# A change to a kernel

A Trainium2 kernel in raw Bass. Each change is traced through the code before it is run; then its result is given, and at the end why.

## The inputs

From the reference program:

~~~python
D_MODEL = 1024
BATCH = 1
SEQ = 256
DEPTH = 2
N_EVEN = (DEPTH + 1) // 2
N_ODD = DEPTH // 2
D_FF = 2816
N_MOD = 9
EPS = 1e-6
ATT_HEADS = 4
ATT_QK_DIM = 64
ATT_V_DIM = 2 * ATT_QK_DIM
QK_COLS = ATT_HEADS * 2 * ATT_QK_DIM
ATT_WIDTH = ATT_HEADS * ATT_V_DIM
Q_BLOCK = 128
POOL_WINDOWS = (2, 4, 8, 16)
POOL_GROUPS = len(POOL_WINDOWS)
POOL_WIDTH = D_MODEL // 2
POOL_GROUP_DIM = POOL_WIDTH // POOL_GROUPS
AB_IN_WIDTH = 2 * QK_COLS + ATT_WIDTH + POOL_WIDTH
MIX_WIDTH = ATT_WIDTH + POOL_WIDTH
CONV_WIDTH = D_MODEL
CONV_K = 3
DN_HEADS = 4
DN_HEAD_DIM = 128
DN_KEY_DIM = DN_HEADS * DN_HEAD_DIM
DN_VAL_DIM = DN_HEADS * DN_HEAD_DIM
DN_CONV = 4
DN_CHUNK = 64
CV_CHANNELS = 512
CV_KERNEL = 31
MLA_HEADS = 4
MLA_Q_LORA = 384
MLA_KV_LORA = 256
MLA_NOPE = 128
MLA_ROPE = 64
MLA_V = 128
ATTN_BLOCK = 128
ROPE_THETA = 10000.0
N_BRANCHES = 3
DEEPNORM_ALPHA = (2 * DEPTH) ** 0.25
DEEPNORM_BETA = (8 * DEPTH) ** -0.25
NORM_EPS = 1e-5
D_IN = sum(IN_SIZES)
def setup_inputs(seed=0):
    out = dict(first_inputs(seed))
    for name, value in second_inputs(seed + 1).items():
        if name != "x":
            out[name + "_2"] = value
    return out
def setup_inputs(seed=0):
    import zlib
    import numpy as np
    out = dict(_drawn_inputs(seed))
    spreads = {}
    factors = {'qk_norm_g': 3.956,
     'lambda_q1': 8.0,
     'lambda_q2': 2.885,
     'subln_g': 2.708,
     'b_gate_2': 8.0,
     'dn_a_log_2': 4.011,
     'dn_dt_bias_2': 3.927,
     'dn_norm_w_2': 8.0,
     'cv_glu_b_2': 8.0,
     'cv_dw_b_2': 8.0,
     'cv_ln_g_2': 8.0,
     'cv_ln_b_2': 8.0,
     'cv_b_pw2_2': 8.0,
     'mla_q_norm_w_2': 8.0,
     'mla_w_uq_2': 2.761,
     'mla_kv_norm_w_2': 8.0}
    for name, (base, spread) in spreads.items():
        noise = np.random.default_rng([zlib.crc32(name.encode()), seed]).standard_normal(out[name].shape)
        drawn = base * np.exp(spread * noise) if base else spread * noise
        out[name] = jnp.asarray(drawn.astype(out[name].dtype))
    for name, factor in factors.items():
        out[name] = (out[name] * factor).astype(out[name].dtype)
    return out
~~~

## The kernel

This version passes the check below. Parts that the changes do not touch are left out, as marked.

~~~python
import math
from contextlib import ExitStack
import concourse.bass as bass
from concourse import mybir
F32 = mybir.dt.float32
F32R = mybir.dt.float32r
BF16 = mybir.dt.bfloat16
I32 = mybir.dt.int32
ALU = mybir.AluOpType
ACT = mybir.ActivationFunctionType
AX = mybir.AxisListType.X
ds = bass.ds
P = 128
T = 256
TT = T // P
D = 1024
KT = D // P
DFF = 2816
PAIRS = DFF // 256
# ... lines 20 to 22 left out
QK_DIM = 64
A_EPS = 1e-6
# ... lines 25 to 35 left out
A_CHUNKS = 4 * FFN_CH + A0_CH + A1_CH
# ... lines 37 to 42 left out
MIX_MEM = 12288
def block_kernel(nc, a, out):
    keep = ExitStack()
    with keep:
        def sb(name, shape, dt=F32):
            return keep.enter_context(nc.sbuf_tensor(name, shape, dt))
        def sem(name):
            return keep.enter_context(nc.semaphore(name))
# ... lines 51 to 58 left out
        work = sb("work", [P, KT, T])
        silu_g = sb("silu_g", [P, 2 * T])
        hid = sb("hid", [P, 2 * T])
# ... lines 62 to 64 left out
        ones = sb("ones", [P, P])
        zeros = sb("zeros", [P, 512], BF16)
        diag = sb("diag", [P, 16, P])
        moment = sb("moment", [P, 32])
        rstd = sb("rstd", [P, 32])
        half_neg = sb("half_neg", [P, 32])
        cmask = sb("cmask", [P, T])
        small = sb("small", [P, 16])
        masked = sb("masked", [P, 2, 2, T])
        probs = sb("probs", [P, 2, 2, T])
        weights = sb("weights", [P, T])
# ... lines 76 to 80 left out
        mix_mem = sb("mix_mem", [P, MIX_MEM])
# ... lines 82 to 84 left out
        inv_freq = sb("inv_freq", [64, 3])
        cos_t = sb("cos_t", [64, T])
        sin_t = sb("sin_t", [64, T])
        cols1 = sb("cols1", [P, 106])
# ... lines 89 to 98 left out
        def flat(t):
            names = " ".join(f"d{i}" for i in range(len(t.shape) - 1))
            return t[:].rearrange(f"p {names} -> p ({names})") if len(t.shape) > 2 else t[:]
# ... lines 102 to 126 left out
        lam_prod = carve(2, parts=QK_DIM)
        lam = carve(4)
# ... lines 129 to 131 left out
        v_tok = carve(TT, 512)
        u_in = carve(4, T)
        win = [carve(4, T) for _ in range(2)]
# ... lines 135 to 140 stand in the diff
        qkv = carve(12, T)
# ... lines 142 to 150 left out
        z_act, glu = shaped(flat(masked), (4, T)), shaped(flat(probs), (4, T))
        conv = shaped(flat(diag)[:, 8 * P:16 * P], (4, T))
# ... lines 153 to 165 left out
        q_rope = shaped(flat(out_sb)[0:64, :], (HEADS, T))
        rot_q = shaped(flat(masked)[0:64, :], (HEADS, T))
        rot_k = weights[0:64, :]
        par = flat(out_sb)
        w_kr = shaped(par[:, 0:512], (KT, 64))
# ... lines 171 to 180 stand in the diff
        lo_ready = sem("lo_ready")
# ... lines 182 to 188 left out
        lam_exp = sem("lam_exp")
# ... lines 190 to 198 left out
        squares = sem("squares")
# ... lines 200 to 207 stand in the diff
        gate_read = sem("gate_read")
# ... lines 209 to 233 left out
        lam_done = sem("lam_done")
        lam_mm = sem("lam_mm")
# ... lines 236 to 240 left out
        lay_cols = sem("lay_cols")
# ... lines 242 to 281 left out
        rope_in = sem("rope_in")
        rope_sin = sem("rope_sin")
        rope_pow = sem("rope_pow")
        rope_conv = sem("rope_conv")
# ... lines 286 to 291 left out
        B0 = A_CHUNKS
# ... lines 293 to 308 left out
        def bc(ap, shape):
            return ap.broadcast_to(list(shape))
# ... lines 311 to 318 left out
        def call_x(l, j):
            return 7 + 3 * l + j
        def call_n(l, j):
            return 6 + 3 * l + j
# ... lines 323 to 333 left out
        CB_GATE, CB_GLU, CB_DW, CB_LNG, CB_LNB, CB_PW2, CB_QN, CB_KVN, CB_DN = 48, 72, 80, 84, 88, 92, 100, 103, 105
        block = keep.enter_context(nc.Block())
        @block.sync
        def _(sp):
# ... lines 338 to 352 left out
            def ffn(wg, wu, wd):
                load(cols_of(wg, 0), KT)
                load(cols_of(wu, 0), KT)
                def pair(i):
                    load(cols_of(wg, i * 256 + 256), KT)
                    load(cols_of(wu, i * 256 + 256), KT)
                    load(rows_of(wd, i), 2)
                base = at.turns
                pair(0)
                with sp.Fori(1, PAIRS - 1) as i:
                    at.turns = base + i - 1
                    pair(i)
                    at.n -= 3
                at.turns = base
                at.n += 3 * (PAIRS - 2)
                load(rows_of(wd, PAIRS - 1), 2)
# ... lines 369 to 432 left out
            sp.wait_ge(stored, 16 * TT)
        @block.gpsimd
        def _(pool):
# ... lines 436 to 466 left out
            for j, name in enumerate(("lambda_q1", "lambda_k1", "lambda_q2", "lambda_k2")):
                pool.dma_start(lam_in[:, j:j + 1], a[name].rearrange("o p -> p o")).then_inc(params2_in, 16)
            pool.dma_start(pool_w[:, :, :], a["pool_w"].rearrange("o g c d -> c (o g) d")).then_inc(params2_in, 16)
            def power(call, n, ready=moments, done=rstd_ready):
                pool.wait_ge(ready, call + 1)
# ... lines 472 to 477 stand in the diff
                    g.tensor_tensor(x_lo[:, k, :], whole[:, k, :], x_hi[:, k, :].bitcast(F32), ALU.subtract)\
                        .then_inc(x_lo_ready, 1)
            def ada_group(f):
                grp = group_of(f)
                if grp is None:
# ... lines 483 to 491 left out
            def windows():
                pool.wait_ge(evac, 8)
                for n, width in enumerate(WINDOWS):
# ... lines 495 to 497 left out
                    g.tensor_tensor(dst[:, n:4, half:T], src[:, n:4, half:T], src[:, n:4, 0:T - half], ALU.add)
                    g.tensor_copy(dst[:, n:4, 0:half], src[:, n:4, 0:half])
                    pool.drain()
                    g.tensor_tensor(inv_count[:, n, :], dst[:, n, :], inv_count[:, n, :], ALU.mult)
# ... lines 502 to 526 stand in the diff
            g.memset(rot[:], 0.0)
# ... lines 528 to 552 left out
            g.tensor_copy(inv_freq[:, 1:2], count_b[:])
            pool.drain()
            g.tensor_scalar(inv_freq[:, 1:2], inv_freq[:, 1:2], -1.0 / 32, None, ALU.mult)
            pool.drain()
# ... lines 557 to 562 stand in the diff
            with pool.Fori(0, 2) as l:
                pool.wait_ge(x_lo_ready, l * 24 + 56)
                for name, r0, n in (("ln1_g_2", 0, 8), ("ln1_b_2", 8, 8), ("ln2_g_2", 16, 8), ("ln2_b_2", 24, 8),
                                    ("ln3_g_2", 32, 8), ("ln3_b_2", 40, 8), ("b_gate_2", CB_GATE, 24),
                                    ("cv_glu_b_2", CB_GLU, 8), ("cv_dw_b_2", CB_DW, 4), ("cv_ln_g_2", CB_LNG, 4),
# ... lines 568 to 575 left out
                pool.dma_start(w_ab[:, :, :], w_in[:, :, C_AB:C_AB + 8]).then_inc(lay_small, 16)
# ... lines 577 to 583 stand in the diff
                for sh in range(TAPS):
                    j = TAPS - 1 - sh
                    if sh == 24:
                        head_power(call_h(l, 1), 8)
# ... lines 588 to 598 stand in the diff
                    if sh:
                        for t in (2, 3):
                            g.tensor_tensor(conv[:, t, sh:T], conv[:, t, sh:T], ptmp[:, t - 2, 0:T - sh], ALU.add)
# ... lines 602 to 606 left out
                pool.dma_start(ukv[:, :, :], a["mla_w_ukv_2"][ds(l, 1)].rearrange("o (k p) n -> p (o k) n", p=P))\
# ... lines 608 to 616 stand in the diff
            at = Place()
# ... lines 618 to 627 left out
            def cols_chunk(bank, vh, vl, kt=KT, n=256, waits=None, order=None, first=0):
# ... lines 629 to 632 left out
                for m in range(n // P):
                    dst = ps[:, bank + m // 2, T * (m % 2):T * (m % 2) + T]
                    for i, k in enumerate(order):
                        if m == 0 and waits is not None:
                            waits(i)
                        last = split_mm(dst, h[:, k, m * P:m * P + P], lw[:, k, m * P:m * P + P],
                                        vh[:, first + k, :], vl[:, first + k, :], i == 0, i == kt - 1)
# ... lines 640 to 646 stand in the diff
                lw = w_lo[s][:].rearrange("p (k n) -> p k n", k=2)
                for m in range(KT):
                    for k in range(2):
                        last = split_mm(acc(m), h[:, k, m * P:m * P + P], lw[:, k, m * P:m * P + P],
# ... lines 651 to 658 stand in the diff
                with pe.Fori(0, PAIRS - 1) as i:
                    at.turns = base + i
                    pe.wait_ge(gate_read, f * PAIRS + i + 1)
                    cols_chunk(0, x_hi, x_lo)
                    pe.wait_ge(hid_made, f * PAIRS + i + 1)
                    cols_chunk(1, x_hi, x_lo)
                    down_chunk(f, i)
                    at.n -= 3
                at.turns = base
                at.n += 3 * (PAIRS - 1)
# ... lines 669 to 675 stand in the diff
                for j in range(width):
                    for t in range(KT):
# ... lines 678 to 699 stand in the diff
                    for t in range(TT):
                        c = i * TT + t
                        last = pe.matmul(ps[:, bank, c:c + 1], src[:, i, t * P:t * P + P], ones[:, 0:1],
                                         start=True, stop=True)
                last.then_inc(hd_stats, 1)
            def head_rows(call, n, bank):
                pe.wait_ge(hd_diag, call + 1)
# ... lines 707 to 741 left out
            pe.wait_ge(x_in, 16 * TT)
            for m in range(KT):
                for t in range(TT):
# ... lines 745 to 753 stand in the diff
                    if j >= 3:
# ... lines 755 to 783 left out
                def score(h, b, bank):
                    for j in range(2):
                        part = slice(64 * j, 64 * j + 64)
# ... lines 787 to 797 left out
                order = [4, 5, 6, 7, 0, 1, 2, 3]
# ... lines 799 to 804 stand in the diff
                        pe.wait_ge(c_copied, j)
# ... lines 806 to 819 left out
                at.n += 9
# ... lines 821 to 840 stand in the diff
                evac0 = call_e(l, 0)
# ... lines 842 to 1013 left out
                branch(2, 0)
# ... lines 1015 to 1020 stand in the diff
                def turn_params():
                    pe.wait_ge(lay_rows, l * (17 * 16) + 17 * 16)
# ... lines 1023 to 1035 stand in the diff
                    last = pe.transpose(ps[:, 4 + 2 * t + m // 4, (m % 4) * P:(m % 4) * P + P],
# ... lines 1037 to 1040 left out
        def _(act):
# ... lines 1042 to 1051 left out
            def ahead(n):
                while at.n < min(n, limit[0]):
                    convert()
            def chunk_done(n):
                act.wait_ge(chunk_used, 3 * at.turns + (n + 1))
            def sq(n, call, b=None):
                for m in range(KT):
                    if b is not None and m % 2 == 0:
                        ahead(b + m // 2 + 3)
                    act.wait_ge(x_new, call * 8 + (m + 1))
                    f(work[:, m, :], x[:, m, :], ACT.Square).then_inc(squares, 1)
            def norm_out(n, shift, dst, gain=lambda k: 1.0):
                for k in range(KT):
                    act.wait_ge(scaled, n * 8 + (k + 1))
                    f(x_hi[:, k, :], work[:, k, :], ACT.Identity, bias=shift(k), scale=gain(k))
                    f(dst[:, k, :], work[:, k, :], ACT.Identity, bias=shift(k), scale=gain(k)).then_inc(x_hi_ready, 1)
            def ffn(b, call):
                def first_half(i, g):
                    chunk_done(g)
                    if not (isinstance(i, int) and i == 0):
                        act.wait_ge(hid_made, call * PAIRS + i)
                    f(silu_g[:], ps[:, 0, :], ACT.Silu).then_inc(gate_read, 1)
                def rounded(i):
                    act.wait_ge(hid_made, call * PAIRS + (i + 1))
                    f(hid_hi[:], hid[:].rearrange("p (k n) -> p k n", k=2), ACT.Copy).then_inc(hid_hi_ready, 1)
                ahead(b + 3)
                first_half(0, b)
                ahead(b + 5)
                rounded(0)
                base = at.turns
                with act.Fori(1, PAIRS - 1) as i:
                    at.turns = base + i - 1
                    first_half(i, b + 2)
                    convert()
                    convert()
                    chunk_done(b + 4)
                    rounded(i)
                    convert()
                    at.n -= 3
                at.turns = base
                at.n += 3 * (PAIRS - 2)
                last = b + 2 + 3 * (PAIRS - 2)
                first_half(PAIRS - 1, last)
                ahead(last + 5)
                chunk_done(last + 2)
                rounded(PAIRS - 1)
                ahead(last + 6)
# ... lines 1099 to 1129 left out
            def mix_a0(b):
# ... lines 1131 to 1146 left out
                for i in range(4):
                    src = ps[:, 2 + i // 2, T * (i % 2):T * (i % 2) + T]
                    col = a_cols[:, 49 + i:50 + i]
# ... lines 1150 to 1155 left out
            def mix_a1(b):
                for j in range(4):
# ... lines 1158 to 1160 left out
                        act.wait_ge(cx_read, j)
# ... lines 1162 to 1167 stand in the diff
            norm_out(0, shift_of(0), work)
            ffn(0, 0)
            sq(1, 1)
# ... lines 1171 to 1177 stand in the diff
            ahead(A_FFN[1] + 3)
            norm_out(2, shift_of(2), work)
            ffn(A_FFN[1], 1)
# ... lines 1181 to 1192 left out
            ffn(A_FFN[3], 3)
# ... lines 1194 to 1202 stand in the diff
                    return ps[:, g % 3, :]
# ... lines 1204 to 1224 left out
                for g in range(6):
# ... lines 1226 to 1234 left out
                    if g == 3:
                        act.wait_ge(ab_mm, l + 1)
                        f(ab[:], ps[:, 3, 0:16].rearrange("p (t n) -> p t n", t=TT), ACT.Copy).then_inc(ab_copied, 1)
                        act.wait_ge(kr_mm, l + 1)
                        f(k_rope[:], ps[0:64, 4, 0:T], ACT.Copy).then_inc(ab_copied, 1)
                    if g == 4:
# ... lines 1241 to 1243 left out
                        f(gl[:, 4, 0:4], head_par[:, 0, :], ACT.Exp).then_inc(ab_exp, 1)
# ... lines 1245 to 1294 left out
                f(work[:, 4:8, :], conv[:], ACT.Square).then_inc(hd_sq, 1)
# ... lines 1296 to 1322 left out
            with act.Fori(0, 2) as l:
# ... lines 1324 to 1326 left out
                col = lambda c0: (lambda k: cols1[:, c0 + k:c0 + k + 1])
                ffn(B0, l * 2 + 4)
                sq(call_n(l, 0), call_x(l, 0))
                act.wait_ge(lay_cols, l + 1)
# ... lines 1331 to 1343 left out
        def _(dve):
# ... lines 1345 to 1353 left out
            def ahead(n):
                while at.n < min(n, limit[0]):
                    convert()
# ... lines 1357 to 1360 left out
            def make_diag(n, done):
                v.tensor_tensor(diag[:, 0:n, :], bc(ident[:].unsqueeze(1), (P, n, P)),
                                bc(rstd[:, 0:n].unsqueeze(2), (P, n, P)), ALU.mult).then_inc(done, 1)
            def mean_moments(bank, n, eps, done):
                v.tensor_scalar(small[:, 0:4], ps[:, bank, 0:4], 1.0 / n, None, ALU.mult)
                dve.drain()
                v.tensor_tensor(small[:, 4:6], small[:, 2:4], small[:, 2:4], ALU.mult)
                dve.drain()
                v.tensor_tensor(small[:, 6:8], small[:, 0:2], small[:, 4:6], ALU.subtract)
                dve.drain()
                v.tensor_scalar(moment[:, 0:2], small[:, 6:8], 0.0, eps, ALU.max, ALU.add).then_inc(done, 1)
            def mean_scales():
                v.scalar_tensor_tensor(out=rstd[:, 2:4], in0=small[:, 2:4], scalar=-1.0, in1=rstd[:, 0:2],
                                       op0=ALU.mult, op1=ALU.mult)
# ... lines 1375 to 1400 stand in the diff
                    v.scalar_tensor_tensor(out=x[:, m, :], in0=acc(m), scalar=gate_col[:, n, m:m + 1], in1=x[:, m, :],
                                           op0=ALU.mult, op1=ALU.add).then_inc(x_new, 1)
            def residual_b(scale, call, last):
                for m in range(KT):
                    acc_done(call, m, last)
                    v.scalar_tensor_tensor(out=x[:, m, :], in0=x[:, m, :], scalar=scale, in1=acc(m),
                                           op0=ALU.mult, op1=ALU.add).then_inc(x_new, 1)
# ... lines 1408 to 1414 left out
            def ada_steps(grp, k, js):
# ... lines 1416 to 1418 left out
                for j in js:
# ... lines 1420 to 1428 left out
                    else:
                        v.scalar_tensor_tensor(out=ada_acc[:, j, :], in0=ada_raw[slot], scalar=ck,
                                               in1=ada_acc[:, j, :], op0=ALU.mult, op1=ALU.add).then_inc(ada_used, 1)
# ... lines 1432 to 1445 left out
            def ffn(b, call, grp=None):
                def made(i, g):
                    dve.drain()
                    dve.wait_ge(gate_read, call * PAIRS + (i + 1))
                    chunk_done(g + 1)
                    if not (isinstance(i, int) and i == 0):
                        dve.wait_ge(hid_hi_ready, call * PAIRS + i)
                    v.tensor_tensor(hid[:], silu_g[:], ps[:, 1, :], ALU.mult).then_inc(hid_made, 1)
                def rest(i):
                    dve.wait_ge(hid_hi_ready, call * PAIRS + (i + 1))
                    lo_of(hid_lo[:], hid[:].rearrange("p (k n) -> p k n", k=2), hid_hi[:]).then_inc(hid_lo_ready, 1)
# ... lines 1457 to 1498 left out
            def acc_done(call, m, last):
                if m in (0, 2, 4):
                    dve.wait_ge(acc_ready, call * 3 + (m // 2 + 1))
                elif m == 6:
                    chunk_done(last)
            def attention(item0, heads, scale):
# ... lines 1505 to 1519 left out
                def weight(it):
# ... lines 1521 to 1534 left out
                    v.scalar_tensor_tensor(out=weights[:, 0:n], in0=probs[:, par, 0, 0:n], scalar=recips[:, it, 0:1],
                                           in1=weights[:, 0:n], op0=ALU.mult, op1=ALU.add).then_inc(at_weights, 1)
# ... lines 1537 to 1541 left out
            def y_rest(count, whole, pair):
                dve.wait_ge(y_hi_ready, count)
                sl = slice(2 * pair, 2 * pair + 2)
                lo_of(y_lo[:, sl, :], whole[:, sl, :], y_hi[:, sl, :]).then_inc(y_lo_ready, 1)
            def head_scales(call, bank, n, inv, eps):
                dve.wait_ge(hd_stats, call + 1)
                v.tensor_scalar(moment[:, 0:n], ps[:, bank, 0:n], inv, eps, ALU.mult, ALU.add).then_inc(hd_moment, 1)
                dve.wait_ge(hd_rstd, call + 1)
# ... lines 1550 to 1582 left out
            def mix_a0(b):
                for j in range(8):
                    ahead(b + j + 3)
                    if j == 5:
                        head_scales(0, 4, 32, 1.0 / QK_DIM, A_EPS)
                        v.tensor_copy(bc_half[:].rearrange("p i (s n) -> p (i s) n", s=2),
                                      bc(rstd[:].unsqueeze(2), (P, 32, 64))).then_inc(hd_diag, 1)
                dve.wait_ge(lam_exp, 1)
# ... lines 1591 to 1606 left out
                for i in range(2):
                    v.scalar_tensor_tensor(
                        out=work[:, 2 * i:2 * i + 2, :], in0=out_sb[:, 2 * i:2 * i + 2, :], scalar=sub_gain[:, 0:1],
                        in1=ps[:, 6 + i, :].rearrange("p (k n) -> p k n", k=2), op0=ALU.mult, op1=ALU.mult)\
# ... lines 1611 to 1616 stand in the diff
                    op0=ALU.mult, op1=ALU.add).then_inc(x_new, 1)
            def mix_a1(b):
                for j in range(4):
# ... lines 1620 to 1626 left out
                    for tap in range(3):
                        for i in range(2):
                            t = 2 * j + i
                            col = a_cols[:, 53 + 8 * tap + t:54 + 8 * tap + t]
                            if tap == 0:
                                v.tensor_scalar(work[:, t, :], vpad[:, i, 0:T], col, None, ALU.mult)
                            else:
                                v.scalar_tensor_tensor(out=work[:, t, :], in0=vpad[:, i, tap:T + tap], scalar=col,
                                                       in1=work[:, t, :], op0=ALU.mult, op1=ALU.add)
# ... lines 1636 to 1638 left out
                    v.tensor_tensor(work[:, 2 * j:2 * j + 2, :], work[:, 2 * j:2 * j + 2, :],
# ... lines 1640 to 1645 stand in the diff
            norm_a(2)
            ffn(A_FFN[1], 1, 2)
            residual_a(2, 1, A_FFN[1] + FFN_CH - 1)
            norm_a(3)
            ffn(A_FFN[2], 2, 3)
# ... lines 1651 to 1654 left out
            residual_chunks(A_MIX[1] + 12, gated(4))
# ... lines 1656 to 1683 stand in the diff
                    dve.wait_ge(evac, call_e(l, g + 1))
                def log_decay():
                    dve.wait_ge(ab_exp, l + 1)
                    v.tensor_scalar(gl[:, 5, :], gl[:, 2, :], 2.0, None, ALU.add)
                    v.tensor_scalar(gl[:, 10, :], gl[:, 3, :], 1.0, None, ALU.add)
# ... lines 1689 to 1713 left out
                def taps(n):
                    for sh in range(tap_at[0], tap_at[0] + n):
                        j = TAPS - 1 - sh
                        for t in (0, 1):
                            wcol = cols3[:, 4 * j + t:4 * j + t + 1]
# ... lines 1719 to 1765 left out
                v.tensor_copy(diag[:, 8:16, :], bc(gl[:, 10, :].unsqueeze(2), (P, 8, P))).then_inc(g_ready, 1)
                ahead(n0 + 12)
                evacuated(9)
                v.tensor_tensor(glu[:, 0:2, :], glu[:, 0:2, :], sig[:], ALU.mult).then_inc(glu_ready, 1)
# ... lines 1770 to 1782 left out
                v.tensor_tensor(glu[:, 2:4, :], glu[:, 2:4, :], sig[:], ALU.mult).then_inc(glu_ready, 1)
# ... lines 1784 to 1802 left out
                for c in range(2):
                    col = gl[:, 8, 4:8] if c == 0 else gl[:, 7, 0:4]
# ... lines 1805 to 1837 left out
                for i in range(2):
                    sl = slice(2 * i, 2 * i + 2)
# ... lines 1840 to 1843 left out
                    v.tensor_tensor(work[:, sl, :], work[:, sl, :], z_act[:, sl, :], ALU.mult).then_inc(y_made, 1)
# ... lines 1845 to 1878 left out
                v.tensor_tensor(merged[:], merged[:], gate[:], ALU.add).then_inc(branch_free, 1)
# ... lines 1880 to 1882 left out
                v.tensor_scalar(moment[:, 2:4], ps[:, 3, 2:4], 1.0 / 256, B_EPS, ALU.mult, ALU.add).then_inc(hd_moment, 1)
# ... lines 1884 to 1901 left out
                v.tensor_tensor(k_rope[:], k_rope[:], rot_k, ALU.add).then_inc(rope_done, 1)
# ... lines 1903 to 1908 left out
                for i in range(5):
                    if i < 4:
                        sl = slice(2 * i, 2 * i + 2)
# ... lines 1912 to 1914 left out
                        v.tensor_tensor(merged[:, sl, :], merged[:, sl, :], gate[:, sl, :], ALU.add).then_inc(y_made, 1)
                    if i:
                        y_rest(call_y(l, 6 + i), merged, i - 1)
                residual_chunks(n0 + 35, lambda m: v.scalar_tensor_tensor(
                    out=x[:, m, :], in0=x[:, m, :], scalar=ALPHA, in1=acc(m), op0=ALU.mult, op1=ALU.add)
                    .then_inc(x_new, 1))
            with dve.Fori(0, 2) as l:
# ... lines 1922 to 1934 stand in the diff
                mix_b(l)
                norm_b(call_n(l, 1), B_EPS)
                ffn(B_FFN[1], l * 2 + 5)
# ... lines 1938 to 1955 left out
~~~

## The check

Each version is built for the chip and then run in the instruction-level simulator with its race detector on. The run must end, and the outputs must be finite and agree with the reference within bounds. A version can fail by a data race, a semaphore race, a deadlock, NaN or inf, wrong values, a read of memory that it has not written, or a refusal by the build. The simulator fills memory that was never written with NaN and refuses most reads of bytes that still belong to an earlier tile. The race detector takes semaphore waits and drains, with what follows from them, as order. Queue order serves between TensorE's matmuls and transposes, except in the row-tile case below; on another engine it does not order a compute instruction's write after an earlier compute instruction's read, whatever the distance. It also counts as data races, when nothing orders them, two engines on one PSUM bank and 32-partition quadrant, reads included; two matmuls from different row tiles of one tiling mode into one bank and quadrant; and two Pool instructions in which different Q7 cores both read or both write the same 16 partitions, the cores being counted from each operand's start partition. A wait on an engine's compute instruction covers its earlier compute instructions. Most reads of SBUF or PSUM bytes last written under another tensor's name are refused, padding included.

## Change 1, to the kernel above

~~~diff
--- before.py
+++ after.py
@@ -135,6 +135,7 @@
         count_i = carve(T).bitcast(I32)
         c_sb = carve(2, T)
         x_rows = shaped(flat(diag), (TT, D))
+        var_row, mean_row, square_row, rstd_row = (flat(diag)[:, T * i:T * i + T] for i in range(4))
         bc_half = diag
         carve = Carve()
         bmat = carve(8, P)
@@ -171,10 +172,10 @@
         w_ab = shaped(par[:, 512:576], (KT, 8))
         rows1, rows2, rows3 = par[0:106, 576:704], par[0:48, 704:832], par[0:124, 832:960]
         y_rows = shaped(flat(mix_mem)[:, 12288 - 2048:12288], (TT, D))
-        level_tmp = mix_mem[:, 0:P]
-        rope_k = mix_mem[0:64, P:P + T].bitcast(I32)
-        count_b = mix_mem[0:64, 3 * P:3 * P + 1].bitcast(I32)
-        pos_i = hid[0:64, 0:T].bitcast(I32)
+        level_tmp = weights[:, 0:P]
+        count_b = weights[0:64, P:P + 1].bitcast(I32)
+        pos_i, angle, turns_f = flat(masked)[0:64, 0:T].bitcast(I32), probs[0:64, 0, 0, :], probs[0:64, 0, 1, :]
+        rope_k = probs[0:64, 1, 0, :].bitcast(I32)
         ps = keep.enter_context(nc.psum_tensor("ps", [P, 8, 512], F32))
         landed = [sem(f"landed{i}") for i in range(RING)]
         hi_ready = sem("hi_ready")
@@ -200,8 +201,6 @@
         stats = sem("stats")
         moments = sem("moments")
         rstd_ready = sem("rstd_ready")
-        diag_ready = sem("diag_ready")
-        rows_ready = sem("rows_ready")
         scaled = sem("scaled")
         x_hi_ready = sem("x_hi_ready")
         x_lo_ready = sem("x_lo_ready")
@@ -472,6 +471,9 @@
                 g.tensor_tensor(rstd[:, 0:n], moment[:, 0:n], half_neg[:, 0:n], ALU.pow).then_inc(done, 1)
             def head_power(call, n):
                 power(call, n, hd_moment, hd_rstd)
+            def norm_power(n):
+                pool.wait_ge(moments, n + 1)
+                g.tensor_tensor(rstd_row, var_row, bc(half_neg[:, 0:1], (P, T)), ALU.pow).then_inc(rstd_ready, 1)
             def x_lo_parts(call, whole):
                 for k in range(KT):
                     pool.wait_ge(x_hi_ready, call * 8 + (k + 1))
@@ -502,25 +504,22 @@
                 pool.drain()
                 last = g.tensor_tensor(inv_count[:], inv_count[:], u_in[:], ALU.subtract)
                 last.then_inc(pooled, 1)
-            power(0, 2)
+            norm_power(0)
             x_lo_parts(0, work)
             ada_group(0)
-            power(1, 2)
+            norm_power(1)
             x_lo_parts(1, work)
             head_power(0, 32)
             windows()
             head_power(1, 8)
-            power(2, 2)
+            norm_power(2)
             x_lo_parts(2, work)
             ada_group(1)
-            power(3, 2)
+            norm_power(3)
             x_lo_parts(3, work)
             ada_group(2)
-            power(4, 2)
+            norm_power(4)
             x_lo_parts(4, work)
-            power(5, 2)
-            x_lo_parts(5, work)
-            x_lo_parts(6, x)
             pool.drain()
             g.memset(levels[:], 0.0)
             g.memset(tri[:], 1.0)
@@ -557,6 +556,9 @@
             g.tensor_tensor(inv_freq[:, 2:3], inv_freq[:, 0:1], inv_freq[:, 1:2], ALU.pow)
             pool.dma_start(pos_i, bc(a["positions_2"], (64, T))).then_inc(rope_in, 16)
             pool.drain().then_inc(rope_pow, 1)
+            norm_power(5)
+            x_lo_parts(5, work)
+            x_lo_parts(6, x)
             def vec(name, l):
                 w = a[name]
                 return w[ds(l, 1), :].rearrange("o (r p) -> (o r) p", p=P)
@@ -577,7 +579,7 @@
                 pool.dma_start(w_kr[:, :, :], w_in[:, :, C_KR:C_KR + 64]).then_inc(lay_small, 16)
                 pool.dma_start(head_par[:, 0, :], bc(a["dn_a_log_2"][ds(l, 1), :], (P, 4))).then_inc(lay_small, 16)
                 pool.dma_start(head_par[:, 1, :], bc(a["dn_dt_bias_2"][ds(l, 1), :], (P, 4))).then_inc(lay_small, 16)
-                power(call_n(l, 0), 2)
+                norm_power(call_n(l, 0))
                 x_lo_parts(call_x(l, 0), x)
                 head_power(call_h(l, 0), 16)
                 pool.wait_ge(glu_ready, l * 2 + 2)
@@ -588,11 +590,9 @@
                     for t in (2, 3):
                         wcol = cols3[:, 4 * j + t:4 * j + t + 1]
                         if sh == 0:
-                            if t == 2:
-                                g.tensor_copy(conv[:, 2:4, :], glu[:, 2:4, :])
-                                pool.drain()
-                            g.tensor_scalar(conv[:, t, :], conv[:, t, :], wcol,
-                                            cols1[:, CB_DW + t:CB_DW + t + 1], ALU.mult, ALU.add)
+                            g.tensor_tensor(conv[:, t, :], glu[:, t, :], bc(wcol, (P, T)), ALU.mult)
+                            pool.drain()
+                            g.tensor_scalar(conv[:, t, :], conv[:, t, :], cols1[:, CB_DW + t:CB_DW + t + 1], None, ALU.add)
                         else:
                             g.tensor_scalar(ptmp[:, t - 2, 0:T - sh], glu[:, t, 0:T - sh], wcol, None, ALU.mult)
                     pool.drain()
@@ -608,9 +608,9 @@
                     .then_inc(mla_w, 16)
                 head_power(call_h(l, 2), 2)
                 head_power(call_h(l, 3), 4)
-                power(call_n(l, 1), 2)
+                norm_power(call_n(l, 1))
                 x_lo_parts(call_x(l, 1), x)
-                power(call_n(l, 2), 2)
+                norm_power(call_n(l, 2))
                 x_lo_parts(call_x(l, 2), x)
         @block.tensor
         def _(pe):
@@ -640,7 +640,20 @@
                 used(last)
             def x_waits(call):
                 return lambda k: pe.wait_ge(x_lo_ready, call * 8 + (k + 1))
-            def down_chunk(call, i, last_pair=False):
+            def norm_stats(n, with_mean, tiles):
+                for m in tiles:
+                    pe.wait_ge(squares, n * 8 + (m + 1))
+                    if with_mean:
+                        pe.matmul(ps[:, 3, 0:T], ones[:], x[:, m, :], start=(m == 0), stop=(m == KT - 1),
+                                  skip_group_check=True)
+                    last = pe.matmul(ps[:, 2, 0:T], ones[:], work[:, m, :], start=(m == 0), stop=(m == KT - 1),
+                                     skip_group_check=True)
+                    if m == KT - 1:
+                        last.then_inc(stats, 1)
+            def clear_sums():
+                for b in range(4, 8):
+                    pe.matmul(ps[:, b, :], zeros[:, 0:P], zeros[:], start=True, stop=True, skip_group_check=True)
+            def down_chunk(call, i, last_pair=False, norm_n=None, with_mean=False):
                 s = take()
                 pe.wait_ge(hid_lo_ready, call * PAIRS + i + 1)
                 h = w_hi[s][:].rearrange("p (k n) -> p k n", k=2)
@@ -651,8 +664,10 @@
                                         hid_hi[:, k, :], hid_lo[:, k, :], False, False)
                     if last_pair and m in (1, 3, 5):
                         last.then_inc(acc_ready, 1)
+                    if norm_n is not None and m in (3, 5):
+                        norm_stats(norm_n, with_mean, (m - 3, m - 2))
                 used(last)
-            def ffn(f, call, before_last=None):
+            def ffn(f, call, norm_n, with_mean=False, before_last=None):
                 cols_chunk(0, x_hi, x_lo, waits=x_waits(call))
                 cols_chunk(1, x_hi, x_lo)
                 base = at.turns
@@ -669,7 +684,7 @@
                 pe.wait_ge(hid_made, f * PAIRS + PAIRS)
                 if before_last:
                     before_last()
-                down_chunk(f, PAIRS - 1, True)
+                down_chunk(f, PAIRS - 1, True, norm_n, with_mean)
             def mod_sums(grp):
                 width, unit0 = GROUPS[grp][1], GROUPS[grp][2]
                 pe.wait_ge(ada_used, unit0 + 8 * width)
@@ -678,22 +693,6 @@
                         last = pe.matmul(ps[:, 1, j * KT + t:j * KT + t + 1], ada_acc[:, j, t * P:t * P + P],
                                          ones[:, 0:1], start=True, stop=True)
                 last.then_inc(mod_summed, 1)
-            def norm(n, call, with_mean, then_ffn=True):
-                for m in range(KT):
-                    pe.wait_ge(squares, n * 8 + (m + 1))
-                    for t in range(TT):
-                        last = pe.matmul(ps[:, 2, t:t + 1], work[:, m, t * P:t * P + P], ones[:, 0:1],
-                                         start=(m == 0 and t == 0), stop=(m == KT - 1), skip_group_check=True)
-                        if with_mean:
-                            last = pe.matmul(ps[:, 2, 2 + t:3 + t], x[:, m, t * P:t * P + P], ones[:, 0:1],
-                                             start=False, stop=(m == KT - 1), skip_group_check=True)
-                last.then_inc(stats, 1)
-                if then_ffn:
-                    for b in range(4, 8):
-                        pe.matmul(ps[:, b, :], zeros[:, 0:P], zeros[:], start=True, stop=True, skip_group_check=True)
-                pe.wait_ge(diag_ready, n + 1)
-                w = (2 if with_mean else 1) * TT
-                pe.matmul(ps[:, 3, 0:w * P], ones[:], diag[:, 0:w, :], start=True, stop=True).then_inc(rows_ready, 1)
             def head_sums(tiles, src, bank, ready, value):
                 pe.wait_ge(ready, value)
                 for i in range(tiles):
@@ -745,9 +744,10 @@
                     last = pe.transpose(acc(m)[:, t * P:t * P + P], x_rows[:, t, m * P:m * P + P], ident[:])
                 last.then_inc(x_turned, 1)
             mod_sums(0)
-            norm(0, 0, False)
-            ffn(0, 0, lambda: mod_sums(1))
-            norm(1, 1, False, False)
+            norm_stats(0, False, range(KT))
+            clear_sums()
+            ffn(0, 0, 1, False, lambda: mod_sums(1))
+            norm_stats(1, False, range(4, KT))
             def mix_a0():
                 for j in range(8):
                     bank = j % 3
@@ -799,6 +799,8 @@
                 for j in range(4):
                     cols_chunk(4 + j, y_hi, y_lo, order=order,
                                waits=(lambda i: pe.wait_ge(y_lo_ready, i // 2 + 1)) if j == 0 else None)
+                    if j:
+                        norm_stats(2, False, (2 * j - 2, 2 * j - 1))
             def mix_a1():
                 def turn(j, first):
                     if not first:
@@ -821,20 +823,24 @@
                 for j in range(4):
                     cols_chunk(4 + j, y_hi, y_lo,
                                waits=(lambda i: pe.wait_ge(y_lo_ready, 4 + i // 2 + 1)) if j == 0 else None)
+                    if j:
+                        norm_stats(5, False, (2 * j - 2, 2 * j - 1))
             pe.wait_ge(lam_done, 1)
-            pe.matmul(ps[:, 2, 400:402], ones[0:64, :], lam_prod[:], start=True, stop=True).then_inc(lam_mm, 1)
+            pe.matmul(ps[:, 3, 400:402], ones[0:64, :], lam_prod[:], start=True, stop=True).then_inc(lam_mm, 1)
             mix_a0()
-            norm(2, 2, False)
-            ffn(1, 2, lambda: mod_sums(2))
-            norm(3, 3, False)
-            ffn(2, 3, lambda: mod_sums(3))
-            norm(4, 4, False, False)
+            norm_stats(2, False, (6, 7))
+            clear_sums()
+            ffn(1, 2, 3, False, lambda: mod_sums(2))
+            norm_stats(3, False, range(4, KT))
+            clear_sums()
+            ffn(2, 3, 4, False, lambda: mod_sums(3))
+            norm_stats(4, False, range(4, KT))
             mix_a1()
-            norm(5, 5, False)
-            ffn(3, 5)
+            norm_stats(5, False, (6, 7))
+            clear_sums()
+            ffn(3, 5, None)
             pe.wait_ge(x_new, 6 * 8 + 8)
-            for b in range(4, 8):
-                pe.matmul(ps[:, b, :], zeros[:, 0:P], zeros[:], start=True, stop=True, skip_group_check=True)
+            clear_sums()
             assert at.n == A_CHUNKS
             def mix_b(l):
                 x_c = call_x(l, 0)
@@ -1015,6 +1021,8 @@
                 for j in range(4):
                     cols_chunk(4 + j, y_hi, y_lo,
                                waits=(lambda i: pe.wait_ge(y_lo_ready, call_y(l, 6) + i // 2 + 1)) if j == 0 else None)
+                    if j:
+                        norm_stats(call_n(l, 1), True, (2 * j - 2, 2 * j - 1))
             with pe.Fori(0, 2) as l:
                 at.turns = l * LAYER_TURNS
                 at.n = B0
@@ -1023,13 +1031,15 @@
                     pe.transpose(ps[:, 2, 0:106], rows1[:], ident[0:106, 0:106])
                     pe.transpose(ps[:, 2, 128:176], rows2[:], ident[0:48, 0:48])
                     pe.transpose(ps[:, 2, 256:380], rows3[:], ident[0:124, 0:124]).then_inc(lay_turned, 1)
-                ffn(l * 2 + 4, l * 3 + 6, turn_params)
-                pe.wait_ge(lay_cols, l + 1)
-                norm(call_n(l, 0), call_x(l, 0), True, False)
+                turn_params()
+                ffn(l * 2 + 4, l * 3 + 6, call_n(l, 0), True, lambda: pe.wait_ge(lay_cols, l + 1))
+                norm_stats(call_n(l, 0), True, range(4, KT))
                 mix_b(l)
-                norm(call_n(l, 1), call_x(l, 1), True)
-                ffn(l * 2 + 5, call_x(l, 1))
-                norm(call_n(l, 2), call_x(l, 2), True)
+                norm_stats(call_n(l, 1), True, (6, 7))
+                clear_sums()
+                ffn(l * 2 + 5, call_x(l, 1), call_n(l, 2), True)
+                norm_stats(call_n(l, 2), True, range(4, KT))
+                clear_sums()
             pe.wait_ge(x_lo_ready, 13 * 8)
             for t in range(TT):
                 for m in range(KT):
@@ -1162,6 +1172,10 @@
                     f(c_sb[:], ps[:, 0, :].rearrange("p (k n) -> p k n", k=2), ACT.Copy).then_inc(c_copied, 1)
                     ahead(n + 6)
                     y_round(4, 2 + j + 1, work, j)
+                    if j == 2:
+                        act.wait_ge(rope_conv, 1)
+                        f(sin_t[:], angle, ACT.Sin)
+                        f(cos_t[:], angle, ACT.Sin, scale=0.5).then_inc(rope_sin, 1)
             sq(0, 0)
             act.wait_ge(mod_ready, 1)
             ahead(3)
@@ -1171,7 +1185,7 @@
             act.wait_ge(mod_ready, 2)
             norm_out(1, shift_of(1), work)
             act.wait_ge(lam_mm, 1)
-            f(lam[:, 1:3], ps[:, 2, 400:402], ACT.Exp).then_inc(lam_exp, 1)
+            f(lam[:, 1:3], ps[:, 3, 400:402], ACT.Exp).then_inc(lam_exp, 1)
             ahead(A_MIX[0] + 3)
             mix_a0(A_MIX[0])
             sq(2, 2, A_MIX[0] + 8)
@@ -1194,9 +1208,6 @@
             for k in range(KT):
                 act.wait_ge(x_new, 6 * 8 + k + 1)
                 f(x_hi[:, k, :], x[:, k, :], ACT.Copy).then_inc(x_hi_ready, 1)
-            act.wait_ge(rope_conv, 1)
-            f(sin_t[:], silu_g[0:64, 0:T], ACT.Sin)
-            f(cos_t[:], silu_g[0:64, 0:T], ACT.Sin, scale=0.5).then_inc(rope_sin, 1)
             def mix_b(l):
                 n0 = B_MIX
                 def bank(g):
@@ -1375,26 +1386,33 @@
                 dve.drain()
             def norm_a(n):
                 dve.wait_ge(stats, n + 1)
-                v.tensor_scalar(moment[:, 0:2], ps[:, 2, 0:2], 1.0 / D, A_EPS, ALU.mult, ALU.add).then_inc(moments, 1)
+                v.tensor_scalar(var_row, ps[:, 2, 0:T], 1.0 / D, A_EPS, ALU.mult, ALU.add).then_inc(moments, 1)
                 dve.wait_ge(rstd_ready, n + 1)
-                make_diag(2, diag_ready)
-                dve.wait_ge(rows_ready, n + 1)
                 for k in range(KT):
                     v.scalar_tensor_tensor(out=work[:, k, :], in0=x[:, k, :], scalar=norm_col[:, n, k:k + 1],
-                                           in1=ps[:, 3, 0:T], op0=ALU.mult, op1=ALU.mult).then_inc(scaled, 1)
+                                           in1=rstd_row, op0=ALU.mult, op1=ALU.mult).then_inc(scaled, 1)
             def norm_b(n, eps):
                 dve.wait_ge(stats, n + 1)
-                mean_moments(2, D, eps, moments)
+                v.tensor_scalar(mean_row, ps[:, 3, 0:T], -1.0 / D, None, ALU.mult)
+                dve.drain()
+                v.tensor_tensor(square_row, mean_row, mean_row, ALU.mult)
+                dve.drain()
+                v.scalar_tensor_tensor(out=var_row, in0=ps[:, 2, 0:T], scalar=1.0 / D, in1=square_row,
+                                       op0=ALU.mult, op1=ALU.subtract)
+                dve.drain()
+                v.tensor_scalar(var_row, var_row, 0.0, eps, ALU.max, ALU.add).then_inc(moments, 1)
+                pairs = [slice(2 * i, 2 * i + 2) for i in range(4)]
+                for sl in pairs[:2]:
+                    v.tensor_tensor(work[:, sl, :], x[:, sl, :], bc(mean_row.unsqueeze(1), (P, 2, T)), ALU.add)
+                dve.drain()
                 dve.wait_ge(rstd_ready, n + 1)
-                mean_scales()
-                make_diag(4, diag_ready)
-                dve.wait_ge(rows_ready, n + 1)
-                for i in range(4):
-                    sl = slice(2 * i, 2 * i + 2)
-                    v.tensor_tensor(work[:, sl, :], x[:, sl, :], bc(ps[:, 3, 0:T].unsqueeze(1), (P, 2, T)), ALU.mult)
+                for i, sl in enumerate(pairs):
+                    v.tensor_tensor(work[:, sl, :], work[:, sl, :], bc(rstd_row.unsqueeze(1), (P, 2, T)), ALU.mult)\
+                        .then_inc(scaled, 2)
+                    if i < 2:
+                        v.tensor_tensor(work[:, pairs[i + 2], :], x[:, pairs[i + 2], :],
+                                        bc(mean_row.unsqueeze(1), (P, 2, T)), ALU.add)
                     dve.drain()
-                    v.tensor_tensor(work[:, sl, :], work[:, sl, :], bc(ps[:, 3, T:2 * T].unsqueeze(1), (P, 2, T)),
-                                    ALU.add).then_inc(scaled, 2)
             def residual_a(n, call, last):
                 for m in range(KT):
                     acc_done(call, m, last)
@@ -1611,6 +1629,29 @@
                         .then_inc(y_made, 1)
                 for i in range(2):
                     y_rest(i + 3, work, i)
+            def rope_angles():
+                dve.wait_ge(rope_pow, 1)
+                dve.wait_ge(rope_in, 16)
+                v.tensor_copy(angle, pos_i)
+                dve.drain()
+                v.tensor_scalar(angle, angle, inv_freq[:, 2:3], None, ALU.mult)
+                dve.drain()
+                v.tensor_scalar(rope_k[:], angle, 1.0 / (2 * math.pi), None, ALU.mult)
+                dve.drain()
+                v.tensor_copy(turns_f, rope_k[:])
+                two_pi = 2 * math.pi
+                part1 = 6.28125
+                part2 = round((two_pi - part1) * 2 ** 21) / 2 ** 21
+                for part in (part1, part2, two_pi - part1 - part2):
+                    dve.drain()
+                    v.scalar_tensor_tensor(out=angle, in0=turns_f, scalar=-part, in1=angle, op0=ALU.mult, op1=ALU.add)
+                dve.drain()
+                v.tensor_scalar(angle, angle, 3.1415925, -3.1415925, ALU.min, ALU.max).then_inc(rope_conv, 1)
+            def rope_cosines():
+                dve.wait_ge(rope_sin, 1)
+                v.tensor_tensor(cos_t[:], cos_t[:], cos_t[:], ALU.mult)
+                dve.drain()
+                v.tensor_scalar(cos_t[:], cos_t[:], -2.0, 1.0, ALU.mult, ALU.add)
             def gated(n):
                 return lambda m: v.scalar_tensor_tensor(
                     out=x[:, m, :], in0=acc(m), scalar=gate_col[:, n, m:m + 1], in1=x[:, m, :],
@@ -1640,6 +1681,10 @@
                                     ps[:, 2, :].rearrange("p (k n) -> p k n", k=2), ALU.mult).then_inc(y_made, 1)
                     ahead(n + 6)
                     y_rest(4 + j + 1, work, j)
+                    if j == 2:
+                        rope_angles()
+                    elif j == 3:
+                        rope_cosines()
             ahead(A_MIX[0] + 3)
             mix_a0(A_MIX[0])
             residual_chunks(A_MIX[0] + 8, gated(1))
@@ -1656,28 +1701,6 @@
             norm_a(5)
             ffn(A_FFN[3], 3)
             residual_a(5, 3, A_FFN[3] + FFN_CH - 1)
-            angle, turns_f = silu_g[0:64, 0:T], hid[0:64, T:2 * T]
-            dve.wait_ge(rope_pow, 1)
-            dve.wait_ge(rope_in, 16)
-            v.tensor_copy(angle, pos_i)
-            dve.drain()
-            v.tensor_scalar(angle, angle, inv_freq[:, 2:3], None, ALU.mult)
-            dve.drain()
-            v.tensor_scalar(rope_k[:], angle, 1.0 / (2 * math.pi), None, ALU.mult)
-            dve.drain()
-            v.tensor_copy(turns_f, rope_k[:])
-            two_pi = 2 * math.pi
-            part1 = 6.28125
-            part2 = round((two_pi - part1) * 2 ** 21) / 2 ** 21
-            for part in (part1, part2, two_pi - part1 - part2):
-                dve.drain()
-                v.scalar_tensor_tensor(out=angle, in0=turns_f, scalar=-part, in1=angle, op0=ALU.mult, op1=ALU.add)
-            dve.drain()
-            v.tensor_scalar(angle, angle, 3.1415925, -3.1415925, ALU.min, ALU.max).then_inc(rope_conv, 1)
-            dve.wait_ge(rope_sin, 1)
-            v.tensor_tensor(cos_t[:], cos_t[:], cos_t[:], ALU.mult)
-            dve.drain()
-            v.tensor_scalar(cos_t[:], cos_t[:], -2.0, 1.0, ALU.mult, ALU.add)
             def mix_b(l):
                 n0 = B_MIX
                 def evacuated(g):
@@ -1922,13 +1945,13 @@
                 at.turns = l * LAYER_TURNS
                 at.n = B0
                 limit[0] = B0 + B_LAYER_CH
-                col = lambda c0: (lambda k: cols1[:, c0 + k:c0 + k + 1])
-                ffn(B0, l * 2 + 4)
+                ahead(B0 + 3)
                 dve.wait_ge(lay_turned, l + 1)
                 v.tensor_copy(cols1[:], ps[:, 2, 0:106])
                 v.tensor_copy(cols2[:], ps[:, 2, 128:176])
                 v.tensor_copy(cols3[:], ps[:, 2, 256:380])
                 dve.drain().then_inc(lay_cols, 1)
+                ffn(B0, l * 2 + 4)
                 residual_b(2 * ALPHA, l * 2 + 4, B_FFN[0] + FFN_CH - 1)
                 norm_b(call_n(l, 0), 4 * B_EPS)
                 ahead(B_MIX + 3)
~~~

### Trace

1. Hunks in order.
- Views: `var_row, mean_row, square_row, rstd_row` are four [P,256] pieces of `diag` columns 0..1023. `level_tmp`, `count_b` move to `weights`, `pos_i` to `masked`, `angle`, `turns_f`, `rope_k` to `probs`.
- Semaphores `diag_ready`, `rows_ready` go.
- Pool: `norm_power` replaces `power`; calls 5 and 6 move behind the constants; the first conv tap changes.
- TensorE: `norm_stats` sums into banks 2 and 3, inside the last `down_chunk` and between output chunks; `clear_sums`; lambda sum moves to bank 3; `turn_params` precedes the FFN.
- ACT: sines move into `mix_a1`, j == 2.
- VectorE: `norm_a`, `norm_b` rewritten; rope work moves into `mix_a1`; `cols1..3` copies precede the layer's first FFN.

2. Views over `diag`. It holds 16*128 = 2048 columns, the rows use 0..1023, and `conv` starts at 1024. `x_rows` and `bc_half` share the tensor name. `norm_a(0)` writes `var_row` after `wait_ge(stats, 1)`, and TensorE's transposes from `x_rows` precede that increment. `bc_half` overwrites `rstd_row` only after `hd_stats`; that TensorE work follows the normalized x, hence `scaled`. No stale bytes or unordered write appear.

3. `norm_power`. VectorE writes `var_row` with `then_inc(moments, 1)`; Pool waits n+1, writes `rstd_row`, increments `rstd_ready`; VectorE waits n+1. The next `var_row` write waits for stats n+1, after VectorE's own `rstd_ready` n. Every operand is in SBUF, starts at partition 0, and the exponent is a step-0 broadcast of `half_neg[:, 0:1]`. Legal and ordered.

4. Does `norm_stats` in `down_chunk` deadlock? At m = 1, `acc_ready` reaches 3c+1; VectorE updates x tiles 0, 1; ACT squares them. At m = 3 TensorE increments again and waits `squares >= 8n+2`. At m = 5 the third increment precedes the wait for 8n+4. `residual` m = 6 needs `chunk_done(last)`, but tiles 6, 7 are awaited only after `used(last)`. ACT must first pass `ahead(last + 6)`: with b the first chunk, last = b+29, the final down chunk is b+32, so conversion reaches b+34. With three slots that would need b+31, already demanded by `chunk_done(last + 2)`. The slot count is left out; the printed `ahead(b + 3)` start fits three. No cycle shows.

5. Mixer output: after chunk j = 1 TensorE waits for squares 0, 1, which need chunk 0; j = 2 waits for tiles 2, 3, needing chunk 1; j = 3 for 4, 5. ACT's `sq(2, 2, A_MIX[0] + 8)` runs `ahead(b+3)`, `ahead(b+4)`, `ahead(b+5)` at m = 0, 2, 4; chunk b+4 with three slots needs chunk b+1, long used. This closes too. Tiles 6, 7 follow the loop, so each tile is summed once, with start at m = 0 and stop at m = 7.

6. Bits and bank conflicts. `start` clears the written bits over the whole bank, as the PSUM page of the Trainium skill states. Bank 2 holds only the square sum, bank 3 only the mean sum, during a norm; accumulators sit in 4 to 7. In `mix_a1` VectorE reads `ps[:, 2, :]`; its `y_rest` for j = 3 follows, and TensorE's first output chunk waits all `y_lo_ready` up to 8 before `norm_stats(5, ...)` writes bank 2. In `mix_a0` the ACT reads of banks 2, 3 feed y tiles that chunk 0 likewise awaits. `mix_b`'s bodies are mostly left out; its first output chunk waits four `y_lo_ready` values of the last call.

7. Removed waits: `diag_ready` held TensorE until VectorE had read bank 2. What follows now? `clear_sums` touches 4 to 7 after squares 8n+8, so every residual read is done. The FFN's `cols_chunk` has `waits=x_waits(call)`, behind `scaled`. The lambda matmul could run beside `norm_a(1)` reading bank 2, but it now writes bank 3, and ACT reads bank 3. The starts of the three mixers are partly left out; they take x through `x_lo_ready` if they multiply x at all.

8. `turn_params` first. It waits `lay_rows` (l+1)*272. Pool issues those loads after `x_lo_ready` l*24+56: 56 covers call 6, 80 covers call 9, the very input of the following FFN. At l = 1 that value implies ACT's norm outputs with old `cols1` are done and VectorE's bank 2, 3 reads are done. VectorE runs `ahead(B0 + 3)`, waits `lay_turned`, copies, and drains into `lay_cols`; TensorE's `before_last` waits it before bank 2 is rewritten. No reversal of waits between them.

9. `norm_b`. Stats cover all reads of `work` and x. mean_row = -mean, square, variance by E - mean², clamp plus eps: each is separated by a drain. Pairs 0, 1 are centred, drain, then i = 0 scales pair 0 and centres 2; drain; i = 1 scales 1 and centres 3; drain; i = 2, 3 scale. `scaled` rises by 2 four times, 8 in total. ACT overwriting x of pair 3 waits for values that come after pair 3's read. Values equal (x - mean)*rstd.

10. Rope. Pool's writes to `weights` and the load into `masked` follow `x_lo_parts(4, work)` plus a drain, past `mix_a0`'s attention. VectorE waits `rope_pow` and `rope_in`; neither depends on `mix_a1` in the printed lines. ACT finishes `y_round` j = 2 before waiting `rope_conv`, VectorE's `y_rest` needs that round, then angles; ACT then signals `rope_sin`, which VectorE awaits only at the end of j = 3. No cycle. `mix_a1`'s printed lines use `work`, `vpad`, `c_sb`, none of these views. Where `levels`, `tri`, `rot` lie is left out, and they are now written during `mix_a1`.

11. Conv tap: product, drain, add of the bias; the same value. The dropped `col` on VectorE has no printed user there.

12. Riskiest is the square wait inside the last `down_chunk`, closed by `acc_ready` increments at m = 1, 3, 5 preceding each wait. Remaining doubt lies in left-out mixer lines and constant placement. No fault was found; the forecast is a pass.

Verdict before the run: it passes the check (chance of passing: 75 in 100).

### Result

The version passed the check.

## Why change 1 passed

A near version failed with a data race:

~~~text
PsumBankConflict: PSUM bank conflict (core 0): DVE READ(ps) and the earlier PE WRITE(ps) both use PSUM bank 2, partitions 0-31, and nothing orders them: the earlier instruction is PE instruction #1688 and engine DVE is only synchronized with PE instructions through #1687.
Prior Instruction I-2115 :  PE Matmult wait:S[lam_done]>=1 out=[dt.float32@ps_set+1424:[[4096, 128], [1, 2]]] in=[dt.float32@mix_mem_set+12137:[[12288, 64], [1, 2]], dt.float32@ones_set:[[128, 64], [1, 128]]] start_tensor_calc=True stop_tensor_calc=True tile_size=(64, 128) tile_position=(0, 0)  update:S[lam_mm]++1
[cut]
~~~

From that version to this one:

~~~diff
--- before.py
+++ after.py
@@ -827,5 +827,5 @@
                         norm_stats(5, False, (2 * j - 2, 2 * j - 1))
             pe.wait_ge(lam_done, 1)
-            pe.matmul(ps[:, 2, 400:402], ones[0:64, :], lam_prod[:], start=True, stop=True).then_inc(lam_mm, 1)
+            pe.matmul(ps[:, 3, 400:402], ones[0:64, :], lam_prod[:], start=True, stop=True).then_inc(lam_mm, 1)
             mix_a0()
             norm_stats(2, False, (6, 7))
@@ -1186,5 +1186,5 @@
             norm_out(1, shift_of(1), work)
             act.wait_ge(lam_mm, 1)
-            f(lam[:, 1:3], ps[:, 2, 400:402], ACT.Exp).then_inc(lam_exp, 1)
+            f(lam[:, 1:3], ps[:, 3, 400:402], ACT.Exp).then_inc(lam_exp, 1)
             ahead(A_MIX[0] + 3)
             mix_a0(A_MIX[0])
~~~

The easiest place to break is the end of `norm_stats(1, False, range(4, KT))`. Its last matmul raises `stats`; `norm_a(1)` then reads `ps[:, 2, 0:T]` on VectorE. The next printed TensorE work is the lambda matmul, behind `pe.wait_ge(lam_done, 1)`.

In the kernel before the change, `pe.wait_ge(diag_ready, n + 1)` stood between them: `make_diag` came after VectorE's bank 2 read, so TensorE could not pass earlier. The change removes that wait.

The near version kept the target `ps[:, 2, 400:402]`. The message names it: `ps_set+1424` is bank 2, column 400 (1424 = 2*512 + 400), written by PE #1688 under `S[lam_done]>=1`, while DVE is synchronized only through #1687, likely the matmul that raised `stats`. The DVE access is likely `norm_a(1)`'s read. Columns 400 to 401 are disjoint from 0 to 255, but the rule, stated in the check and on the PSUM page, is bank and quadrant.

The passing version writes and reads `ps[:, 3, 400:402]`. With `with_mean` False this norm never writes bank 3, and `norm_a` now takes `rstd_row` from SBUF, so VectorE does not read bank 3 there. ACT's read waits `lam_mm`.

The trace in hindsight. The forecast was right. Step 7 decided it: with `diag_ready` gone, the lambda matmul could overlap `norm_a(1)` reading bank 2, "but it now writes bank 3". The near message names the lambda matmul and an unordered VectorE read of bank 2, which fits that pair; the line of the read is cut from it. Step 12 ranks the square wait in the last `down_chunk` as riskiest, and the pass agrees that it closes. Step 4's three slots, the mixer starts in step 7, most of `mix_b` in step 6 and the place of `levels`, `tri`, `rot` in step 10 rested on left-out lines. The pass settles these for the checker; overlap on a chip was not run.

To carry over. When a cross-engine handshake is removed from a norm, check the next TensorE write to the bank that VectorE still reads, even when its columns are disjoint. Moving that write to a bank that no other engine accesses unordered at that point restores safety without a wait.
